# A change to a kernel

A Trainium2 kernel in Tile for eight cores. Each change is traced through the code before it is run; then its result is given, and at the end why.

## The inputs

From the reference program:

~~~python
D_MODEL = 2048
BATCH = 1
SEQ = 256
DEPTH = 1
CHUNK = 64
CONV_WIDTH = 1024
CONV_K = 3
SGU_WIDTH = 1024
SGU_HEADS = 8
SGU_HEAD_DIM = SGU_WIDTH // SGU_HEADS
SGU_BLOCK = 128
N_BRANCH = 2
IN_COLS = 3 * CONV_WIDTH + 2 * SGU_WIDTH + N_BRANCH * D_MODEL
N_GROUPS = 4
EXPERTS_PER_GROUP = 4
N_EXPERTS = N_GROUPS * EXPERTS_PER_GROUP
TOP_K_INNER = 2
D_EXPERT = D_MODEL // 4
EPS = 1e-6
kernel_name = 'hybrid_shortconv_sgu_hiermoe_block'
_drawn_inputs = setup_float32
def setup_float32(seed: int = 0) -> dict:
    key = jax.random.key(0)
    ks = jax.random.split(key, 20)
    f32 = jnp.float32
    nrm = lambda k, shape, scale: jax.random.normal(k, shape, f32) * scale
    L = DEPTH
    return {
        'x': jax.random.normal(ks[0], (BATCH, SEQ, D_MODEL), f32),
        'norm_mix_g': 1.0 + nrm(ks[1], (L, D_MODEL), 0.02),
        'w_in': nrm(ks[2], (L, D_MODEL, IN_COLS), D_MODEL ** -0.5),
        'conv_w': nrm(ks[3], (L, CONV_K, CONV_WIDTH), CONV_K ** -0.5),
        'sgu_ln_g': 1.0 + nrm(ks[4], (L, SGU_WIDTH), 0.02),
        'sgu_ln_b': nrm(ks[5], (L, SGU_WIDTH), 0.02),
        'sgu_w_s': nrm(ks[6], (L, SGU_HEADS, SGU_BLOCK, SGU_BLOCK), SGU_BLOCK ** -0.5),
        'sgu_b_s': 1.0 + nrm(ks[7], (L, SGU_HEADS, SGU_BLOCK), 0.02),
        'w_up_conv': nrm(ks[8], (L, CONV_WIDTH, D_MODEL), CONV_WIDTH ** -0.5),
        'w_up_sgu': nrm(ks[9], (L, SGU_WIDTH, D_MODEL), SGU_WIDTH ** -0.5),
        'w_out': nrm(ks[10], (L, D_MODEL, D_MODEL), D_MODEL ** -0.5),
        'norm_ffn_g': 1.0 + nrm(ks[11], (L, D_MODEL), 0.02),
        'w_router_group': nrm(ks[12], (L, D_MODEL, N_GROUPS), D_MODEL ** -0.5),
        'b_router_group': nrm(ks[13], (L, N_GROUPS), 0.01),
        'w_router_expert': nrm(ks[14], (L, D_MODEL, N_EXPERTS), D_MODEL ** -0.5),
        'b_router_expert': nrm(ks[15], (L, N_EXPERTS), 0.01),
        'w_exp_gate': nrm(ks[16], (L, N_EXPERTS, D_MODEL, D_EXPERT), D_MODEL ** -0.5),
        'w_exp_up': nrm(ks[17], (L, N_EXPERTS, D_MODEL, D_EXPERT), D_MODEL ** -0.5),
        'w_exp_down': nrm(ks[18], (L, N_EXPERTS, D_EXPERT, D_MODEL), D_EXPERT ** -0.5),
        'norm_final_g': 1.0 + nrm(ks[19], (D_MODEL,), 0.02),
    }
def setup_float32(seed=0):
    import zlib
    import numpy as np
    out = dict(_drawn_inputs(seed))
    spreads = {}
    factors = {'sgu_ln_g': 8.0,
     'sgu_ln_b': 8.0,
     'sgu_b_s': 5.62,
     'norm_ffn_g': 3.001,
     'b_router_group': 8.0,
     'b_router_expert': 8.0,
     'norm_final_g': 2.91}
    for name, (base, spread) in spreads.items():
        noise = np.random.default_rng([zlib.crc32(name.encode()), seed]).standard_normal(out[name].shape)
        drawn = base * np.exp(spread * noise) if base else spread * noise
        out[name] = __import__('jax').numpy.asarray(drawn.astype(out[name].dtype))
    for name, factor in factors.items():
        out[name] = (out[name] * factor).astype(out[name].dtype)
    return out
def setup_inputs():
    return {k: jnp.asarray(v).astype(jnp.bfloat16) for k, v in setup_float32(0).items()}
~~~

## The kernel

This version passes the check below.

~~~python
import concourse.bass as bass
import concourse.tile as tile
from concourse import mybir
BF = mybir.dt.bfloat16
F16 = mybir.dt.float16
YSC = 2.0 ** -5
F32 = mybir.dt.float32
OP = mybir.AluOpType
AF = mybir.ActivationFunctionType
AX = mybir.AxisListType
ALL = ("core_a", "core_b", "hbm")
GROUPS = [list(range(8))]
EPS = 1e-6
D = 2048
C = 64
SQD = float(D) ** 0.5
WINDOW = 4
def input_shard_spec():
    return {
        "w_up_conv": (None, None, ALL),
        "w_up_sgu": (None, None, ALL),
        "w_out": (None, None, ALL),
        "norm_ffn_g": (None, ALL),
        "w_router_group": (None, ALL, None),
        "w_router_expert": (None, ALL, None),
        "w_exp_gate": (None, ALL, None, None),
        "w_exp_up": (None, ALL, None, None),
        "w_exp_down": (None, ALL, None, None),
        "norm_final_g": (ALL,),
    }
def kernel(tc, ins, outs):
    nc = tc.nc
    V, S, G, T, SP = nc.vector, nc.scalar, nc.gpsimd, nc.tensor, nc.sync
    out = outs[0]
    x = ins["x"][0]
    w_in = ins["w_in"][0]
    SYNC = mybir.DependencyInfo(mybir.DependencyClass.Sync, mybir.DependencyReason.DATA)
    from contextlib import ExitStack
    with ExitStack() as es:
        es.enter_context(nc.allow_non_contiguous_dma(reason="small parameters"))
        P1 = es.enter_context(tc.sbuf_pool(name="main", bufs=1))
        PS = es.enter_context(tc.psum_pool(name="ps", bufs=8))
        def sb(shape, dt, name, tag=None):
            return P1.tile(shape, dt, name=name, tag=tag or name)
        def bank(name, dt=F32):
            return PS.tile([128, 512] if dt == F32 else [128, 1024], dt, name=name, tag="bank")
        sp_pid = SP.partition_id()
        v_pid = V.partition_id()
        es.enter_context(tc.manual_schedule())
        wrm = sb([128, 512], BF, "wrm", "us")
        V.memset(wrm[:], 0.0)
        def keep_warm(n):
            p = bank("idle")
            for _ in range(n):
                T.matmul(p[:], wrm[:, 0:128], wrm[:], start=True, stop=True)
        keep_warm(11)
        warm = sb([128, 2], F32, "warm")
        V.memset(warm[:], 0.0)
        S.activation(warm[:, 1:2], warm[:, 0:1], AF.Gelu_apprx_tanh)
        dio = sb([128, 128], mybir.dt.int32, "dio")
        G.iota(dio[:], [[1, 128]], base=0, channel_multiplier=-1)
        diof = sb([128, 128], F32, "diof")
        V.tensor_copy(diof[:], dio[:])
        idf = sb([128, 128], F32, "idf")
        V.tensor_scalar(idf[:], diof[:], 0.0, None, OP.is_equal)
        idb = sb([128, 128], BF, "idb")
        V.tensor_copy(idb[:], idf[:])
        idh = sb([128, 128], F16, "idh")
        V.tensor_copy(idh[:], idf[:])
        utri = sb([128, 128], BF, "utri")
        V.tensor_scalar(utri[:], diof[:], 0.0, None, OP.is_gt)
        onesf = sb([128, 128], F32, "onesf")
        V.memset(onesf[:], 1.0)
        onesb = sb([128, 128], BF, "onesb")
        V.memset(onesb[:], 1.0)
        io64i = sb([128, C], mybir.dt.int32, "io64i")
        G.iota(io64i[:], [[1, C]], base=1, channel_multiplier=0)
        io64 = sb([128, C], F32, "io64")
        V.tensor_copy(io64[:], io64i[:])
        tie = sb([128, 4, 4], F32, "tie")
        V.memset(tie[:], 1.2e-38)
        for e in range(4):
            V.memset(tie[:, e, e:e + 1], 1e38)
            if e:
                V.memset(tie[:, e, 0:e], 0.0)
        tbl = sb([128, 8], F32, "tbl")
        V.memset(tbl[:, 0:4], YSC)
        V.memset(tbl[:, 4:8], 0.0)
        msk = sb([128, 2], F32, "msk")
        V.tensor_copy(msk[:, 0:1], tbl[:, bass.ds(v_pid, 1)])
        V.tensor_scalar(msk[:, 1:2], msk[:, 0:1], -1.0, YSC, OP.mult, OP.add)
        inflight = []
        def load(dst, src):
            i = SP.dma_start(out=dst, in_=src)
            if len(inflight) >= WINDOW:
                tc.add_manual_dep(i.ins, inflight[-WINDOW].ins.name, SYNC, reason="window")
            inflight.append(i)
        q4 = sp_pid & 3
        t4 = sp_pid >> 2
        qg = G.partition_id() & 3
        gmr = sb([16, 128], BF, "gmr")
        G.dma_start(out=gmr[:], in_=ins["norm_mix_g"][0].rearrange("(k p) -> k p", p=128))
        wsi = sb([128, 2, 128], BF, "wsi")
        G.dma_start(out=wsi[:], in_=ins["sgu_w_s"][0].rearrange("h i j -> i h j")[:, bass.ds(qg * 2, 2), :])
        lnb = sb([1, 256], BF, "lnb")
        G.dma_start(out=lnb[:], in_=ins["sgu_ln_b"][:, bass.ds(qg * 256, 256)])
        bsr = sb([1, 2, 128], BF, "bsr")
        G.dma_start(out=bsr[:], in_=ins["sgu_b_s"][:, bass.ds(qg * 2, 2), :])
        prm = sb([4, 256], BF, "prm")
        G.dma_start(out=prm[0:3, :], in_=ins["conv_w"][0][:, bass.ds(qg * 256, 256)])
        G.dma_start(out=prm[3:4, :], in_=ins["sgu_ln_g"][:, bass.ds(qg * 256, 256)])
        x_sb = sb([128, 2, D], BF, "x_sb")
        for hf in range(2):
            for blk in range(2):
                load(x_sb[:, blk, hf * 1024:hf * 1024 + 1024], x[blk * 128:(blk + 1) * 128, hf * 1024:hf * 1024 + 1024])
        w_pk = w_in.rearrange("(k p) c -> p k c", p=128)
        win = {}
        for nm, off in (("A", 1024 + t4 * 3072), ("B", 2048 + t4 * 1024), ("C", 0)):
            win[nm] = sb([128, 16, 256], BF, "win_" + nm)
            for q in range(4):
                load(win[nm][:, q * 4:q * 4 + 4, :], w_pk[:, q * 4:q * 4 + 4, bass.ds(q4 * 256 + off, 256)])
        wg_gate = []
        for j, off in enumerate((7168, 5120)):
            t = sb([128, 16, 256], BF, f"win_g{j}")
            wg_gate.append(t)
            for q in range(4):
                load(t[:, q * 4:q * 4 + 4, :], w_pk[:, q * 4:q * 4 + 4, bass.ds(sp_pid * 256 + off, 256)])
        wupc = sb([128, 8, 256], BF, "wupc")
        wups = sb([128, 8, 256], BF, "wups")
        for t, key in ((wups, "w_up_sgu"), (wupc, "w_up_conv")):
            for q in range(2):
                load(t[:, q * 4:q * 4 + 4, :], ins[key][0].rearrange("(k p) c -> p k c", p=128)[:, q * 4:q * 4 + 4, :])
        wout = sb([128, 16, 256], BF, "wout")
        for q in range(4):
            load(wout[:, q * 4:q * 4 + 4, :],
                 ins["w_out"][0].rearrange("(k p) c -> p k c", p=128)[:, q * 4:q * 4 + 4, :])
        wexp = {}
        for nm, key in (("g", "w_exp_gate"), ("u", "w_exp_up")):
            for e in range(2):
                wexp[nm, e] = sb([128, 16, 512], BF, f"we_{nm}{e}")
            for q in range(8):
                for e in range(2):
                    load(wexp[nm, e][:, q * 2:q * 2 + 2, :],
                         ins[key][0, e].rearrange("(k p) f -> p k f", p=128)[:, q * 2:q * 2 + 2, :])
        mhalf = sb([128, 2], F32, "mhalf")
        V.memset(mhalf[:], -0.5)
        def rpow(dst, ssum, eps, n=2):
            t = sb([128, n], F32, dst.tensor.name + "_v")
            V.tensor_scalar(t[:], ssum, eps, None, OP.add)
            G.tensor_tensor(dst, t[:], mhalf[:, 0:n], OP.pow)
        st_l = sb([128, 8, 12], F32, "st_l")
        ys_l = sb([128, 8, 2, 256], F16, "ys_l")
        mo_l = sb([128, 2080], F32, "mo_l")
        m_l = mo_l[:, 0:2048].bitcast(F16).rearrange("p (b r d t) -> p b r d t", b=2, r=8, d=2)
        o_l = mo_l[:].rearrange("p (b r c) -> p b r c", b=2, r=8)
        lg_l = sb([128, 8, 42], F32, "lg_l")
        ysf = ys_l[:].rearrange("p a b c -> p (a b c)").bitcast(BF)
        y_l = [ysf[:, j * 1024:j * 1024 + 1024].rearrange("p (r c) -> p r c", r=8) for j in range(2)]
        y_x = [ysf[:, j:j + 2048].rearrange("p (r c) -> p r c", r=8) for j in (2048, 0, 2048)]
        o_x = sb([128, 2, 8, 130], F32, "o_x")
        h_l = o_x[:].rearrange("p b r c -> p (b r c)")[:, 0:2048].bitcast(BF).rearrange("p (b r c) -> p b r c", b=2, r=8)
        cc = es.enter_context(tc.collective(
            replica_groups=GROUPS, sems=17,
            shared_outs=[st_l[:], ys_l[:], mo_l[:], lg_l[:], o_x[:]]))
        semi = iter(cc.sems)
        def send(dst, src, pat="R p f -> S p R f", **kw):
            s = next(semi)
            kw = kw or dict(repeat=pat)
            inc = cc.remote_dma_broadcast_einops(dst, src, remote_sem=s, **kw)
            return lambda: cc.wait_inc(s, inc, acquire=[dst])
        junk = sb([128, 1024], BF, "junk")
        junk2 = sb([128, 1024], BF, "junk2", "hres")
        ssx = sb([128, 2, 2], F32, "ssx")
        ssx2 = sb([128, 2], F32, "ssx2")
        rs = sb([128, 2], F32, "rs")
        xs = x_sb[:].bitcast(F16)
        xo = sb([128, 2, 256], BF, "xo")
        for hf in range(2):
            cols = slice(hf * 1024, hf * 1024 + 1024)
            S.activation(junk[:], x_sb[:, 0, cols], AF.Square, accum_out=ssx[:, 0, hf:hf + 1])
            V.scalar_tensor_tensor(junk2[:], x_sb[:, 1, cols], 1.0, x_sb[:, 1, cols], OP.mult, OP.mult,
                                   accum_out=ssx[:, 1, hf:hf + 1])
        S.copy(xo[:], x_sb[:, :, bass.ds(S.partition_id() * 256, 256)])
        V.scalar_tensor_tensor(ssx2[:], ssx[:, :, 0], D * EPS, ssx[:, :, 1], OP.add, OP.add)
        G.tensor_tensor(rs[:], ssx2[:], mhalf[:], OP.pow)
        z = sb([128, 2, 258], F32, "z")
        G.memset(z[:, :, 0:2], 0.0)
        gmix = sb([128, 16], F32, "gmix")
        pgm = bank("pgm", BF)
        T.transpose(pgm[:, 0:16], gmr[:], idb[0:16, 0:16])
        V.tensor_scalar(gmix[:], pgm[:, 0:16], SQD, None, OP.mult)
        WT = sb([128, 2, 128], BF, "WT")
        Tm = sb([128, 2, 128], F32, "Tm")
        lnbb = sb([128, 256], BF, "lnbb")
        pw = bank("pw", BF)
        pT = bank("pT")
        T.matmul(pT[:, 256:512], onesb[0:1, :], lnb[:], start=True, stop=True)
        S.copy(lnbb[:], pT[:, 256:512])
        for hd in range(2):
            T.transpose(pw[:, hd * 128:hd * 128 + 128], wsi[:, hd, :], idb[:])
        S.copy(WT[:].rearrange("p h i -> p (h i)"), pw[:, 0:256])
        G.memset(WT[64:128, :, 0:64], 0.0)
        for hf in range(2):
            for blk in range(2):
                cols = slice(hf * 1024, hf * 1024 + 1024)
                V.tensor_scalar(xs[:, blk, cols], x_sb[:, blk, cols], rs[:, blk:blk + 1], None, OP.mult)
        keep_warm(7)
        xT = sb([128, 16, 256], F16, "xT")
        for kg in range(4):
            pt = bank("pt", F16)
            for k4 in range(4):
                k = kg * 4 + k4
                for blk in range(2):
                    T.transpose(pt[:, k4 * 256 + blk * 128:k4 * 256 + blk * 128 + 128],
                                xs[:, blk, k * 128:k * 128 + 128], idh[:])
            if kg % 2:
                for k4 in range(4):
                    k = kg * 4 + k4
                    S.activation(xT[:, k, :], pt[:, k4 * 256:k4 * 256 + 256], AF.Copy, scale=gmix[:, k:k + 1])
            else:
                V.tensor_tensor(xT[:, kg * 4:kg * 4 + 4, :], pt[:].rearrange("p (k t) -> p k t", k=4),
                                gmix[:, kg * 4:kg * 4 + 4].unsqueeze(2).to_broadcast([128, 4, 256]), OP.mult)
        for hd in range(2):
            hs = slice(hd * 128, hd * 128 + 128)
            T.matmul(pT[:, hs], lnbb[:, hs], WT[:, hd, :], start=True, stop=False)
            T.matmul(pT[:, hs], onesb[0:1, :], bsr[:, hd, :], start=False, stop=True)
        S.activation(Tm[:].rearrange("p h i -> p (h i)"), pT[:, 0:256], AF.Copy, scale=msk[:, 1:2])
        pprm = bank("pprm", BF)
        for hd in range(2):
            T.transpose(pprm[:, hd * 4:hd * 4 + 4], prm[:, hd * 128:hd * 128 + 128], idb[0:4, 0:4])
        cwl = pprm[:, 0:8].rearrange("p (h q) -> p h q", h=2)
        lngf = sb([128, 2], F32, "lngf")
        V.tensor_scalar(lngf[:], cwl[:, :, 3], msk[:, 1:2], None, OP.mult)
        cwf = sb([128, 2, 3], F32, "cwf")
        V.tensor_scalar(cwf[:], cwl[:, :, 0:3], msk[:, 0:1], None, OP.mult)
        rows = sb([1, 532], BF, "rows")
        G.dma_start(out=rows[:, 0:256], in_=ins["norm_ffn_g"][:, :])
        G.dma_start(out=rows[:, 256:512], in_=ins["norm_final_g"][:].unsqueeze(0))
        G.dma_start(out=rows[:, 512:516], in_=ins["b_router_group"][:, :])
        G.dma_start(out=rows[:, 516:532], in_=ins["b_router_expert"][:, :])
        wr = sb([128, 2, 20], BF, "wr")
        G.dma_start(out=wr[:, :, 0:4], in_=ins["w_router_group"][0].rearrange("(k p) g -> p k g", p=128))
        G.dma_start(out=wr[:, :, 4:20], in_=ins["w_router_expert"][0].rearrange("(k p) g -> p k g", p=128))
        def proj(nm, cb, ks=range(16)):
            p = pj[nm, cb]
            for k in ks:
                T.matmul(p[:, 0:256], win[nm][:, k, cb * 128:cb * 128 + 128], xT[:, k, :], start=k == 0, stop=k == 15)
        pj = {}
        vg = sb([128, 2, 256], F32, "vg")
        cA = sb([128, 2, 256], F32, "cA", "th1")
        for cb in range(2):
            pj["A", cb] = bank(f"pA{cb}")
            proj("A", cb)
            S.activation(vg[:, cb, :], pj["A", cb][:, 0:256], AF.Gelu_apprx_tanh)
            V.tensor_copy(cA[:, cb, :], pj["A", cb][:, 0:256])
        pbc = bank("pbc")
        pbr = bank("pbr")
        T.matmul(pbc[:], onesb[0:1, :], rows[:, 0:512], start=True, stop=True)
        T.matmul(pbr[:, 0:20], onesb[0:1, :], rows[:, 512:532], start=True, stop=True)
        for j in range(2):
            T.matmul(pbr[:, 20 + j:21 + j], rows[:, j * 128:j * 128 + 128], onesb[0:1, 0:1], start=True, stop=True)
        gffn = sb([128, 256], F32, "gffn")
        gfin = sb([128, 256], F32, "gfin")
        rbf = sb([128, 22], F32, "rbf")
        S.copy(gffn[:], pbc[:, 0:256])
        S.activation(gfin[:], pbc[:, 256:512], AF.Copy, scale=SQD)
        V.tensor_copy(rbf[:], pbr[:, 0:22])
        pj["B", 0] = bank("pB0")
        proj("B", 0, range(8))
        pvT = bank("pvT")
        for blk in range(2):
            for cb in range(2):
                T.transpose(pvT[:, blk * 256 + cb * 128:blk * 256 + cb * 128 + 128],
                            vg[:, cb, blk * 128:blk * 128 + 128], idf[:])
        stt = sb([128, 12], F32, "stt")
        for blk in range(2):
            V.bn_stats(stt[:, blk * 6:blk * 6 + 6], pvT[:, blk * 256:blk * 256 + 256])
        got_st = send(st_l[:], stt[:])
        proj("B", 0, range(8, 16))
        ug = sb([128, 2, 256], F32, "ug")
        ugl = sb([128, 2, 256], F32, "ugl", "th0")
        tu = sb([128, 2, 2, 128], F32, "tu", "gl0")
        cv = sb([128, 2, 256], F32, "cv")
        mv = sb([128, 2, 2], F32, "mv")
        rstd = sb([128, 2], F32, "rstd")
        xh = sb([128, 2, 256], F16, "xh")
        nmr = sb([128, 2], F32, "nmr")
        def after_b(cb):
            p = pj["B", cb][:, 0:256]
            V.tensor_tensor(z[:, cb, 2:258], p, cA[:, cb, :], OP.mult)
            S.activation(ug[:, cb, :], p, AF.Gelu_apprx_tanh)
            S.activation(cv[:, cb, :], z[:, cb, 0:256], AF.Copy, scale=cwf[:, cb, 0:1])
            G.tensor_tensor(tu[:, cb], ug[:, cb, :].rearrange("p (b i) -> p b i", b=2),
                            Tm[:, cb, :].unsqueeze(1).to_broadcast([128, 2, 128]), OP.mult)
            V.scalar_tensor_tensor(cv[:, cb, :], z[:, cb, 1:257], cwf[:, cb, 1:2], cv[:, cb, :], OP.mult, OP.add)
            V.scalar_tensor_tensor(cv[:, cb, :], z[:, cb, 2:258], cwf[:, cb, 2:3], cv[:, cb, :], OP.mult, OP.add)
        after_b(0)
        pj["B", 1] = bank("pB1")
        proj("B", 1)
        got_st()
        for blk in range(2):
            stb = sb([128, 4, 6], F32, f"stb{blk}")
            V.tensor_copy(stb[:], st_l[:, 4:8, blk * 6:blk * 6 + 6])
            V.bn_aggr(mv[:, blk, :], stb[:].rearrange("p r s -> p (r s)"))
        rpow(rstd[:], mv[:, :, 1], EPS)
        after_b(1)
        V.scalar_tensor_tensor(nmr[:], mv[:, :, 0], -1.0, rstd[:], OP.mult, OP.mult)
        for blk in range(2):
            S.activation(xh[:, blk, :], pvT[:, blk * 256:blk * 256 + 256], AF.Identity,
                         bias=nmr[:, blk:blk + 1], scale=rstd[:, blk:blk + 1])
        for cb in range(2):
            S.activation(ugl[:, cb, :], ug[:, cb, :], AF.Copy, scale=lngf[:, cb:cb + 1])
        tuf = tu[:].rearrange("p h b i -> p h (b i)")
        for cb in range(2):
            pj["C", cb] = bank(f"pC{cb}")
            proj("C", cb)
            V.tensor_tensor(cv[:, cb, :], pj["C", cb][:, 0:256], cv[:, cb, :], OP.mult)
            V.tensor_tensor(tuf[:, cb, :], tuf[:, cb, :], cv[:, cb, :], OP.add)
        ys = sb([128, 2, 256], F16, "ys")
        for hd in range(2):
            pm = bank(f"pm{hd}")
            for blk in range(2):
                T.matmul(pm[:, blk * 128:blk * 128 + 128], xh[:, blk, hd * 128:hd * 128 + 128], WT[:, hd, :],
                         start=True, stop=True)
            V.tensor_tensor(ugl[:, hd, :], pm[:, 0:256], ugl[:, hd, :], OP.mult)
            V.tensor_tensor(ys[:, hd, :], ugl[:, hd, :], tuf[:, hd, :], OP.add)
        got_ys = send(ys_l[:], ys[:], "R p a f -> S p R a f")
        wrf = sb([128, 2, 20], F32, "wrf")
        for j in range(2):
            G.tensor_scalar(wrf[:, j, :], wr[:, j, :], rbf[:, 20 + j:21 + j], None, OP.mult)
        fl = "p c t -> p (c t)"
        pgate = [bank(f"pgate{j}") for j in range(2)]
        def gate(j, db):
            for k in range(16):
                T.matmul(pgate[j][:, db * 256:db * 256 + 256], wg_gate[j][:, k, db * 128:db * 128 + 128], xT[:, k, :],
                         start=k == 0, stop=k == 15)
        th = []
        for j, db in ((0, 0), (0, 1), (1, 0), (1, 1)):
            gate(j, db)
            if db:
                t = sb([128, 2, 256], F32, f"th{j}")
                S.activation(t[:].rearrange(fl), pgate[j][:], AF.Tanh, scale=0.5)
                th.append(t)
        dume = sb([128, 1], F32, "dume")
        S.activation(dume[:], th[1][:, 0, 0:1], AF.Exp)
        wd = {}
        for f in range(4):
            t = sb([128, 2, D], BF, f"wd{f}", ("win_A", "win_B", "win_C", "win_g0")[f])
            for e in range(2):
                wd[e, f] = t[:, e]
                load(wd[e, f], ins["w_exp_down"][0, e].rearrange("(f p) c -> f p c", p=128)[f])
        got_ys()
        pup = {}
        for blk in range(2):
            for j, wt in ((1, wups), (0, wupc)):
                p = bank(f"pup{j}{blk}")
                pup[j, blk] = p
                for db in range(2):
                    for k in range(8):
                        T.matmul(p[:, db * 128:db * 128 + 128], wt[:, k, db * 128:db * 128 + 128],
                                 ys_l[:, 4 * j + k // 2, k % 2, blk * 128:blk * 128 + 128], start=k == 0, stop=k == 7)
        keep_warm(6)
        mT = sb([128, 2, 2, 128], F16, "mT")
        ma = sb([128, 2, 2, 128], F32, "ma", "gl0")
        mb = sb([128, 2, 2, 128], F32, "mb", "gl1")
        got_m = []
        pv3 = lambda p: p[:, 0:256].rearrange("p (d t) -> p d t", d=2)
        for blk in range(2):
            tb = slice(blk * 128, blk * 128 + 128)
            V.scalar_tensor_tensor(mb[:, blk], th[0][:, :, tb], 1.0, pv3(pup[1, blk]), OP.add, OP.mult)
            V.scalar_tensor_tensor(ma[:, blk], th[1][:, :, tb], 1.0, pv3(pup[0, blk]), OP.add, OP.mult)
            V.tensor_tensor(mT[:, blk], ma[:, blk], mb[:, blk], OP.add)
            got_m.append(send(m_l[:, blk].rearrange("p r d t -> p r (d t)"), mT[:, blk].rearrange("p d t -> p (d t)")))
        hres = sb([128, 2, 256], F32, "hres")
        hb = sb([128, 2, 256], BF, "hb")
        hT = sb([128, 2, 256], F32, "hT", "th1")
        sq = sb([128, 256], BF, "sq")
        lgp = sb([128, 2, 21], F32, "lgp")
        got_h = []
        plg = bank("plg")
        po = [bank(f"po{blk}") for blk in range(2)]
        pht = [bank(f"pht{blk}") for blk in range(2)]
        def logits(blk):
            for j in range(2):
                T.matmul(plg[:, blk * 20:blk * 20 + 20], hT[:, blk, j * 128:j * 128 + 128], wrf[:, j, :],
                         start=j == 0, stop=j == 1)
            V.tensor_copy(lgp[:, blk, 0:20], plg[:, blk * 20:blk * 20 + 20])
        for blk in range(2):
            got_m[blk]()
            for k in range(16):
                T.matmul(po[blk][:, 0:256], m_l[:, blk, k // 2, k % 2, :], wout[:, k, :], start=k == 0, stop=k == 15)
            if blk:
                logits(0)
            V.scalar_tensor_tensor(hres[:, blk, :], po[blk][:, 0:256], 0.5 / YSC, xo[:, blk, :], OP.mult, OP.add)
            for j in range(2):
                T.transpose(pht[blk][:, j * 128:j * 128 + 128], hres[:, blk, j * 128:j * 128 + 128], idf[:])
            S.copy(hT[:, blk, :], pht[blk][:, 0:256])
            S.activation(sq[:], hres[:, blk, :], AF.Square, accum_out=lgp[:, blk, 20:21])
            V.tensor_tensor(hb[:, blk, :], hres[:, blk, :], gffn[:], OP.mult)
            if blk == 0:
                got_h.append(send(h_l[:, 0], hb[:, 0, :]))
        logits(1)
        keep_warm(24)
        got_lg = send(lg_l[:], lgp[:].rearrange("p b q -> p (b q)"))
        got_h.append(send(h_l[:, 1], hb[:, 1, :]))
        got_lg()
        lgs = sb([128, 2, 20], F32, "lgs")
        ss2 = sb([128, 2], F32, "ss2")
        rs2 = sb([128, 2], F32, "rs2")
        lgv = lg_l[:].rearrange("p r (b q) -> p b q r", b=2)
        V.tensor_reduce(ss2[:], lgv[:, :, 20, :], AX.X, OP.add)
        rpow(rs2[:], ss2[:], D * EPS)
        for blk in range(2):
            V.tensor_reduce(lgs[:, blk, :], lgv[:, blk, 0:20, :], AX.X, OP.add)
        L = sb([128, 2, 20], F32, "L")
        V.tensor_tensor(L[:], lgs[:], rs2[:].unsqueeze(2).to_broadcast([128, 2, 20]), OP.mult)
        V.scalar_tensor_tensor(L[:], L[:], SQD, rbf[:, 0:20].unsqueeze(1).to_broadcast([128, 2, 20]), OP.mult, OP.add)
        L10 = L[:].rearrange("p b (g e) -> p (b g) e", e=4)
        mx = sb([128, 10], F32, "mx")
        V.tensor_reduce(mx[:], L10, AX.X, OP.max)
        E = sb([128, 2, 20], F32, "E")
        E10 = E[:].rearrange("p b (g e) -> p (b g) e", e=4)
        V.tensor_tensor(E10, L10, mx[:].unsqueeze(2).to_broadcast([128, 10, 4]), OP.subtract)
        S.activation(E[:], E[:], AF.Exp)
        GT = sb([128, 10, 4, 4], F32, "GT")
        Lp = L10.unsqueeze(2).to_broadcast([128, 10, 4, 4])
        Le = L10.unsqueeze(3).to_broadcast([128, 10, 4, 4])
        V.tensor_tensor(GT[:], Lp, Le, OP.subtract)
        V.tensor_tensor(GT[:], GT[:], tie[:].unsqueeze(1).to_broadcast([128, 10, 4, 4]), OP.is_ge)
        rank = sb([128, 2, 5, 4], F32, "rank")
        V.tensor_reduce(rank[:].rearrange("p b g e -> p (b g) e"), GT[:], AX.X, OP.add)
        ohg = sb([128, 2, 4], F32, "ohg")
        V.tensor_scalar(ohg[:], rank[:, :, 0, :], 0.0, None, OP.is_equal)
        Ab = sb([128, 2, 4, 4], BF, "Ab")
        for blk in range(2):
            V.scalar_tensor_tensor(Ab[:, blk], rank[:, blk, 1:5, :], 1.5,
                                   ohg[:, blk].unsqueeze(2).to_broadcast([128, 4, 4]), OP.is_lt, OP.mult)
        A16 = Ab[:].rearrange("p b g e -> p b (g e)")
        pp = bank("pp")
        T.matmul(pp[:, 0:16], utri[:], A16[:, 0, :], start=True, stop=True)
        T.matmul(pp[:, 16:32], onesb[:], A16[:, 0, :], start=True, stop=False)
        T.matmul(pp[:, 16:32], utri[:], A16[:, 1, :], start=False, stop=True)
        for blk in range(2):
            T.matmul(pp[:, 32:48], onesb[:], A16[:, blk, :], start=blk == 0, stop=blk == 1)
        pos = sb([128, 2, 16], F32, "pos")
        V.scalar_tensor_tensor(pos[:], pp[:, 0:32].rearrange("p (b e) -> p b e", b=2), 1.0, A16, OP.add, OP.mult)
        Pob = sb([128, 2, 2, C], BF, "Pob")
        def own_onehot(src):
            V.tensor_tensor(Pob[:], io64[:].unsqueeze(1).unsqueeze(1).to_broadcast([128, 2, 2, C]),
                            src[:, :, bass.ds(v_pid * 2, 2)].unsqueeze(3).to_broadcast([128, 2, 2, C]), OP.is_equal)
            G.tensor_copy(Po[:], Pobf)
        Po = sb([128, 2, 2 * C], F32, "Po")
        Pobf = Pob[:].rearrange("p b e s -> p b (e s)")
        own_onehot(pos)
        cmax = sb([128, 1], F32, "cmax")
        V.tensor_reduce(cmax[:], pp[:, 32:48], AX.X, OP.max)
        cnt = sb([128, 1], mybir.dt.int32, "cnt")
        V.tensor_copy(cnt[:], cmax[:])
        got_h[0]()
        got_h[1]()
        x2T = sb([128, 16, 2 * C], BF, "x2T", "wupc")
        def gather():
            for kg in range(4):
                pgt = bank("pgt")
                for k4 in range(4):
                    k = kg * 4 + k4
                    for blk in range(2):
                        T.matmul(pgt[:, k4 * 128:k4 * 128 + 128], h_l[:, blk, k // 2, (k % 2) * 128:(k % 2) * 128 + 128],
                                 Pobf[:, blk, :], start=blk == 0, stop=blk == 1)
                if kg % 2:
                    V.tensor_copy(x2T[:, kg * 4:kg * 4 + 4, :], pgt[:].rearrange("p (k s) -> p k s", k=4))
                else:
                    S.copy(x2T[:, kg * 4:kg * 4 + 4, :], pgt[:].rearrange("p (k s) -> p k s", k=4))
        gather()
        RW = sb([128, 2, 3], F32, "RW")
        ws = sb([128, 2], F32, "ws")
        pgs = sb([128, 2], F32, "pgs")
        V.tensor_reduce(pgs[:], E[:, :, 0:4], AX.X, OP.add)
        WE = sb([128, 2, 16], F32, "WE")
        V.tensor_tensor(WE[:], A16, E[:, :, 4:20], OP.mult)
        V.tensor_reduce(ws[:], WE[:], AX.X, OP.add)
        V.tensor_tensor(ws[:], ws[:], pgs[:], OP.mult)
        V.reciprocal(ws[:], ws[:])
        V.tensor_tensor(RW[:, :, 1:3], WE[:, :, bass.ds(v_pid * 2, 2)], ws[:].unsqueeze(2).to_broadcast([128, 2, 2]), OP.mult)
        V.tensor_copy(RW[:, :, 0], rs2[:])
        Pall2 = sb([128, 2, 2, 16, C], BF, "Pall2", "win_g1")
        Pall = Pall2[:, 0]
        GtX = Pall2[:, 1].rearrange("p b e s -> p (b e s)").rearrange("p (b r t) -> p b r t", b=2, r=8)
        Gt = sb([128, 2, 8, 128], BF, "Gt", "xT")
        def all_onehots(src):
            for blk in range(2):
                V.tensor_tensor(Pall[:, blk], io64[:].unsqueeze(1).to_broadcast([128, 16, C]),
                                src[:, blk, :].unsqueeze(2).to_broadcast([128, 16, C]), OP.is_equal)
        def transpose_onehots(dst):
            for blk in range(2):
                pgT = bank("pgT", BF)
                for r in range(8):
                    T.transpose(pgT[:, r * 128:r * 128 + 128],
                                Pall[:, blk, 2 * r:2 * r + 2, :].rearrange("p e s -> p (e s)"), idb[:])
                S.copy(dst[:, blk], pgT[:].rearrange("p (r t) -> p r t", r=8))
        all_onehots(pos)
        rss = sb([128, 3], F32, "rss")
        tg = sb([128, 512], F32, "tg", "th0")
        hid = sb([128, 512], BF, "hid", "hidb")
        def gate_up(hT_, gt_):
            pge = bank("pge")
            pue = bank("pue")
            for k in range(16):
                for e in range(2):
                    T.matmul(pge[e * 64:e * 64 + 64, :], x2T[:, k, e * C:e * C + C], wexp["g", e][:, k, :],
                             start=k == 0, stop=k == 15)
            psl = bank("psl")
            for blk in range(2):
                T.matmul(psl[:, 0:3], Po[:, blk, :], RW[:, blk, :], start=blk == 0, stop=blk == 1)
            V.tensor_scalar(rss[:, 0:1], psl[:, 0:1], 0.5 * SQD, None, OP.mult)
            V.tensor_tensor(rss[:, 1:2], rss[:, 0:1], psl[:, 0:1], OP.mult)
            for e in range(2):
                q = slice(e * 64, e * 64 + 64)
                V.scalar_tensor_tensor(rss[q, 2:3], rss[q, 1:2], SQD, psl[q, 1 + e:2 + e], OP.mult, OP.mult)
            S.activation(tg[:], pge[:], AF.Tanh, scale=rss[:, 0:1])
            V.scalar_tensor_tensor(tg[:], tg[:], 1.0, pge[:], OP.add, OP.mult)
            transpose_onehots(gt_)
            for k in range(16):
                for e in range(2):
                    T.matmul(pue[e * 64:e * 64 + 64, :], x2T[:, k, e * C:e * C + C], wexp["u", e][:, k, :],
                             start=k == 0, stop=k == 15)
            for hf in range(2):
                cs2 = slice(hf * 256, hf * 256 + 256)
                V.scalar_tensor_tensor(hid[:, cs2], pue[:, cs2], rss[:, 2:3], tg[:, cs2], OP.mult, OP.mult)
                phT = bank("phT", BF)
                for f in range(2):
                    T.transpose(phT[:, f * 128:f * 128 + 128], hid[:, hf * 256 + f * 128:hf * 256 + f * 128 + 128], idb[:])
                (V.tensor_copy if hf else S.copy)(hT_[:, hf * 2:hf * 2 + 2, :],
                                                  phT[:, 0:256].rearrange("p (f s) -> p f s", f=2))
        hidT = sb([128, 4, 128], BF, "hidT")
        gate_up(hidT, Gt)
        def wcols(e, f, j):
            hf, rq = j // 2, j % 2
            return wd[e, f].rearrange("p (r h c) -> p r h c", r=8, h=2)[:, rq * 4:rq * 4 + 4, hf, :]
        yo = sb([128, 2, 8, 128], BF, "yo", "wups")
        def down(hT_, on_half):
            py = [bank(f"py{j}") for j in range(4)]
            for f in range(4):
                for j in range(4):
                    for e in range(2):
                        T.matmul(py[j][e * 64:e * 64 + 64, :], hT_[:, f, e * 64:e * 64 + 64], wcols(e, f, j),
                                 start=f == 0, stop=f == 3)
            for hf in range(2):
                for rq in range(2):
                    on_half(hf, rq, py[hf * 2 + rq][:].rearrange("p (r c) -> p r c", r=4))
        posx = sb([128, 2, 16], F32, "posx")
        obx = sb([128, 2, 130], F32, "obx", "vg")
        hidX = sb([128, 4, 128], BF, "hidX", "mT")
        yx = yo[:].rearrange("p a r c -> p (a r c)").rearrange("p (r a c) -> p r a c", r=8, a=2)
        def more(p):
            V.tensor_scalar(posx[:], pos[:], float(-C * p), None, OP.add)
            own_onehot(posx)
            gather()
            all_onehots(posx)
            gate_up(hidX, GtX)
            def put(hf, rq, src):
                (V.tensor_copy if rq else S.copy)(yx[:, rq * 4:rq * 4 + 4, hf, :], src)
            down(hidX, put)
            send(y_x[p - 1], yx.rearrange("p r a c -> p r (a c)"), rearrange="R P S F -> S P R F")()
            for blk in range(2):
                pz = bank("pz")
                for r in range(8):
                    T.matmul(pz[:, 0:256], GtX[:, blk, r, :], y_x[p - 1][:, r, :], start=r == 0, stop=r == 7)
                V.tensor_tensor(hres[:, blk, :], pz[:, 0:256], hres[:, blk, :], OP.add)
        got_y = []
        def put(hf, rq, src):
            (V.tensor_copy if rq else S.copy)(yo[:, hf, rq * 4:rq * 4 + 4, :], src)
            if rq:
                got_y.append(send(y_l[hf], yo[:, hf], rearrange="R P S F -> S P R F"))
        down(hidT, put)
        ob = sb([128, 2, 130], F32, "ob")
        pacc = {}
        got_o = []
        for hf in range(2):
            for blk in range(2):
                pacc[blk, hf] = bank(f"pacc{blk}{hf}")
                T.matmul(pacc[blk, hf][:, 0:128], idf[:], hres[:, blk, hf * 128:hf * 128 + 128], start=True, stop=False)
        for hf in range(2):
            got_y[hf]()
            for blk in range(2):
                p = pacc[blk, hf][:, 0:128]
                for r in range(8):
                    T.matmul(p, Gt[:, blk, r, :], y_l[hf][:, r, :], start=False, stop=r == 7)
                V.tensor_tensor(ob[:, blk, hf * 64:hf * 64 + 64].bitcast(BF), p, gfin[:, hf * 128:hf * 128 + 128], OP.mult)
                S.activation(sq[:, 0:128], p, AF.Square, accum_out=ob[:, blk, 128 + hf:129 + hf])
                if hf:
                    got_o.append(send(o_l[:, blk], ob[:, blk, :]))
        for hf in range(2):
            for blk in range(2):
                V.tensor_copy(hres[:, blk, hf * 128:hf * 128 + 128], pacc[blk, hf][:, 0:128])
        nmax = nc.values_load(cnt[0:1, 0:1], engines=[mybir.EngineType.PE, mybir.EngineType.DVE,
                                                      mybir.EngineType.Activation, mybir.EngineType.Pool],
                              min_val=0, max_val=256)
        with tc.If(nmax > C):
            for blk in range(2):
                got_o[blk]()
            more(1)
            with tc.If(nmax > 2 * C):
                more(2)
                with tc.If(nmax > 3 * C):
                    more(3)
            got_x = []
            G.memset(obx[:, :, 129:130], 0.0)
            for blk in range(2):
                V.tensor_tensor(obx[:, blk, 0:128].bitcast(BF), hres[:, blk, :], gfin[:], OP.mult)
                S.activation(sq[:], hres[:, blk, :], AF.Square, accum_out=obx[:, blk, 128:129])
                got_x.append(send(o_x[:, blk], obx[:, blk, :]))
            for blk in range(2):
                got_x[blk]()
                V.tensor_copy(o_l[:, blk], o_x[:, blk])
        fss = sb([128, 2], F32, "fss")
        rsf = [sb([128, 1], F32, f"rsf{blk}") for blk in range(2)]
        ofin = sb([128, 2, 8, 256], BF, "ofin", "we_g0")
        for blk in range(2):
            got_o[blk]()
            V.tensor_reduce(fss[:, blk:blk + 1], o_l[:, blk, :, 128:130], AX.XY, OP.add)
            rpow(rsf[blk][:], fss[:, blk:blk + 1], D * EPS, 1)
            dst = out[0, blk * 128:blk * 128 + 128, :].rearrange("p (r c) -> p r c", r=8)
            for h in range(2):
                a, b, c = h * 4, h * 4 + 3, h * 4 + 4
                V.tensor_scalar(ofin[:, blk, a:b, :], o_l[:, blk, a:b, 0:128].bitcast(BF), rsf[blk][:], None, OP.mult)
                S.activation(ofin[:, blk, b:c, :], o_l[:, blk, b:c, 0:128].bitcast(BF), AF.Copy, scale=rsf[blk][:])
                SP.dma_start(out=dst[:, a:c, :], in_=ofin[:, blk, a:c, :])
~~~

## The check

Each version is built for the chip and then run in the instruction-level simulator with its race detector on. The run must end, and the outputs must be finite and agree with the reference within bounds. A version can fail by a data race, a semaphore race, a deadlock, NaN or inf, wrong values, a read of memory that it has not written, or a refusal by the build. The simulator fills memory that was never written with NaN and refuses most reads of bytes that still belong to an earlier tile. Tile gives a tile its slot at its first write; tiles of one tag take their slots in the order in which the code first writes them, while other ready work may be reordered; a deadlock over slots is found when the kernel is built.

## Change 1, to the kernel above

~~~diff
--- before.py
+++ after.py
@@ -1,6 +1,8 @@
 import concourse.bass as bass
 import concourse.tile as tile
 from concourse import mybir
+from concourse.libnrt import PhysicalAddress
+from concourse.replica_groups import get_dma_mask_from_physical, logical_to_physical_core_id
 BF = mybir.dt.bfloat16
 F16 = mybir.dt.float16
 YSC = 2.0 ** -5
@@ -44,6 +46,7 @@
             return P1.tile(shape, dt, name=name, tag=tag or name)
         def bank(name, dt=F32):
             return PS.tile([128, 512] if dt == F32 else [128, 1024], dt, name=name, tag="bank")
+        pid = nc.partition_id()
         sp_pid = SP.partition_id()
         v_pid = V.partition_id()
         es.enter_context(tc.manual_schedule())
@@ -160,7 +163,7 @@
         o_x = sb([128, 2, 8, 130], F32, "o_x")
         h_l = o_x[:].rearrange("p b r c -> p (b r c)")[:, 0:2048].bitcast(BF).rearrange("p (b r c) -> p b r c", b=2, r=8)
         cc = es.enter_context(tc.collective(
-            replica_groups=GROUPS, sems=17,
+            replica_groups=GROUPS, sems=18,
             shared_outs=[st_l[:], ys_l[:], mo_l[:], lg_l[:], o_x[:]]))
         semi = iter(cc.sems)
         def send(dst, src, pat="R p f -> S p R f", **kw):
@@ -348,7 +351,9 @@
             t = sb([128, 2, D], BF, f"wd{f}", ("win_A", "win_B", "win_C", "win_g0")[f])
             for e in range(2):
                 wd[e, f] = t[:, e]
-                load(wd[e, f], ins["w_exp_down"][0, e].rearrange("(f p) c -> f p c", p=128)[f])
+            for cs in ((slice(0, 1024), slice(1024, 2048)) if f == 3 else (slice(0, 2048),)):
+                for e in range(2):
+                    load(wd[e, f][:, cs], ins["w_exp_down"][0, e].rearrange("(f p) c -> f p c", p=128)[f][:, cs])
         got_ys()
         pup = {}
         for blk in range(2):
@@ -540,14 +545,18 @@
         yo = sb([128, 2, 8, 128], BF, "yo", "wups")
         def down(hT_, on_half):
             py = [bank(f"py{j}") for j in range(4)]
-            for f in range(4):
+            for f in range(3):
                 for j in range(4):
                     for e in range(2):
                         T.matmul(py[j][e * 64:e * 64 + 64, :], hT_[:, f, e * 64:e * 64 + 64], wcols(e, f, j),
-                                 start=f == 0, stop=f == 3)
-            for hf in range(2):
-                for rq in range(2):
-                    on_half(hf, rq, py[hf * 2 + rq][:].rearrange("p (r c) -> p r c", r=4))
+                                 start=f == 0, stop=False)
+            for rq in range(2):
+                for hf in range(2):
+                    j = hf * 2 + rq
+                    for e in range(2):
+                        T.matmul(py[j][e * 64:e * 64 + 64, :], hT_[:, 3, e * 64:e * 64 + 64], wcols(e, 3, j),
+                                 start=False, stop=True)
+                    on_half(hf, rq, py[j][:].rearrange("p (r c) -> p r c", r=4))
         posx = sb([128, 2, 16], F32, "posx")
         obx = sb([128, 2, 130], F32, "obx", "vg")
         hidX = sb([128, 4, 128], BF, "hidX", "mT")
@@ -559,7 +568,7 @@
             all_onehots(posx)
             gate_up(hidX, GtX)
             def put(hf, rq, src):
-                (V.tensor_copy if rq else S.copy)(yx[:, rq * 4:rq * 4 + 4, hf, :], src)
+                (V.tensor_copy if hf else S.copy)(yx[:, rq * 4:rq * 4 + 4, hf, :], src)
             down(hidX, put)
             send(y_x[p - 1], yx.rearrange("p r a c -> p r (a c)"), rearrange="R P S F -> S P R F")()
             for blk in range(2):
@@ -569,13 +578,12 @@
                 V.tensor_tensor(hres[:, blk, :], pz[:, 0:256], hres[:, blk, :], OP.add)
         got_y = []
         def put(hf, rq, src):
-            (V.tensor_copy if rq else S.copy)(yo[:, hf, rq * 4:rq * 4 + 4, :], src)
+            (V.tensor_copy if hf else S.copy)(yo[:, hf, rq * 4:rq * 4 + 4, :], src)
             if rq:
                 got_y.append(send(y_l[hf], yo[:, hf], rearrange="R P S F -> S P R F"))
         down(hidT, put)
         ob = sb([128, 2, 130], F32, "ob")
         pacc = {}
-        got_o = []
         for hf in range(2):
             for blk in range(2):
                 pacc[blk, hf] = bank(f"pacc{blk}{hf}")
@@ -588,17 +596,41 @@
                     T.matmul(p, Gt[:, blk, r, :], y_l[hf][:, r, :], start=False, stop=r == 7)
                 V.tensor_tensor(ob[:, blk, hf * 64:hf * 64 + 64].bitcast(BF), p, gfin[:, hf * 128:hf * 128 + 128], OP.mult)
                 S.activation(sq[:, 0:128], p, AF.Square, accum_out=ob[:, blk, 128 + hf:129 + hf])
-                if hf:
-                    got_o.append(send(o_l[:, blk], ob[:, blk, :]))
+        so = [next(semi), next(semi)]
+        for arm in tc.SwitchCoreId([mybir.EngineType.Pool]):
+            base = arm.logical - arm.logical % 8
+            phys = [logical_to_physical_core_id(base + r, arm.node_id_4, trn_type="TRN2") for r in range(8)]
+            to = PhysicalAddress.from_phys(phys[0], node_id=arm.node_id_4)
+            masks = [get_dma_mask_from_physical(p, phys[0]) for p in phys]
+            me = arm.logical % 8
+            for blk in range(2):
+                cc.remote_dma(o_l[:, blk, me, :], ob[:, blk, :], remote_sem=so[blk], pid=to.pnc,
+                              routing_id=to.rid, dma_engine_mask=masks[me])
+            if me == 0:
+                for blk in range(2):
+                    cc.wait_inc(so[blk], sum(bin(m).count("1") for m in masks), acquire=[o_l[:, blk]])
+        fss = sb([128, 2], F32, "fss")
+        rsf = [sb([128, 1], F32, f"rsf{blk}") for blk in range(2)]
+        ofin = sb([128, 2, 8, 256], BF, "ofin", "wout")
+        def final(src):
+            for blk in range(2):
+                V.tensor_reduce(fss[:, blk:blk + 1], src[:, blk, :, 128:130], AX.XY, OP.add)
+                rpow(rsf[blk][:], fss[:, blk:blk + 1], D * EPS, 1)
+                dst = out[0, blk * 128:blk * 128 + 128, :].rearrange("p (r c) -> p r c", r=8)
+                for h in range(2):
+                    a, b, c = h * 4, h * 4 + 3, h * 4 + 4
+                    V.tensor_scalar(ofin[:, blk, a:b, :], src[:, blk, a:b, 0:128].bitcast(BF), rsf[blk][:], None, OP.mult)
+                    S.activation(ofin[:, blk, b:c, :], src[:, blk, b:c, 0:128].bitcast(BF), AF.Copy, scale=rsf[blk][:])
+                    SP.dma_start(out=dst[:, a:c, :], in_=ofin[:, blk, a:c, :])
+        with tc.If(pid == 0):
+            final(o_l)
         for hf in range(2):
             for blk in range(2):
                 V.tensor_copy(hres[:, blk, hf * 128:hf * 128 + 128], pacc[blk, hf][:, 0:128])
-        nmax = nc.values_load(cnt[0:1, 0:1], engines=[mybir.EngineType.PE, mybir.EngineType.DVE,
+        nmax = nc.values_load(cnt[0:1, 0:1], engines=[mybir.EngineType.PE, mybir.EngineType.DVE, mybir.EngineType.SP,
                                                       mybir.EngineType.Activation, mybir.EngineType.Pool],
                               min_val=0, max_val=256)
         with tc.If(nmax > C):
-            for blk in range(2):
-                got_o[blk]()
             more(1)
             with tc.If(nmax > 2 * C):
                 more(2)
@@ -612,17 +644,4 @@
                 got_x.append(send(o_x[:, blk], obx[:, blk, :]))
             for blk in range(2):
                 got_x[blk]()
-                V.tensor_copy(o_l[:, blk], o_x[:, blk])
-        fss = sb([128, 2], F32, "fss")
-        rsf = [sb([128, 1], F32, f"rsf{blk}") for blk in range(2)]
-        ofin = sb([128, 2, 8, 256], BF, "ofin", "we_g0")
-        for blk in range(2):
-            got_o[blk]()
-            V.tensor_reduce(fss[:, blk:blk + 1], o_l[:, blk, :, 128:130], AX.XY, OP.add)
-            rpow(rsf[blk][:], fss[:, blk:blk + 1], D * EPS, 1)
-            dst = out[0, blk * 128:blk * 128 + 128, :].rearrange("p (r c) -> p r c", r=8)
-            for h in range(2):
-                a, b, c = h * 4, h * 4 + 3, h * 4 + 4
-                V.tensor_scalar(ofin[:, blk, a:b, :], o_l[:, blk, a:b, 0:128].bitcast(BF), rsf[blk][:], None, OP.mult)
-                S.activation(ofin[:, blk, b:c, :], o_l[:, blk, b:c, 0:128].bitcast(BF), AF.Copy, scale=rsf[blk][:])
-                SP.dma_start(out=dst[:, a:c, :], in_=ofin[:, blk, a:c, :])
+            final(o_x)
~~~

### Trace

1. Hunks in order.
 - Two imports.
 - `pid = nc.partition_id()`.
 - `sems=17` becomes 18.
 - `wd` loads: both `e` per `f`, with `f == 3` cut into columns 0:1024 and 1024:2048.
 - `down`: `f` 0..2 first, then `f` 3 bank by bank with `rq` outer.
 - Both `put` functions choose the engine by `hf`.
 - The `o_l` broadcasts and `got_o` go. A `SwitchCoreId` block on Pool sends `ob` to logical core 0 of the group and waits there on `so`.
 - `final` is a function; `ofin` moves from tag `we_g0` to `wout`; `If(pid == 0): final(o_l)`.
 - `nmax` is also loaded on SP.
 - The overflow block loses its `got_o` waits and its copy to `o_l`, and ends in `final(o_x)`.

2. Semaphore count. `send` draws st, ys, m0, m1, h0, lg, h1, y0, y1: nine. `so` draws two, making 11. `more(1..3)` draws three, making 14, and the two `o_x` sends make 16. Before the change the `o_l` sends took the two that `so` takes, also 16, against 17. `iter(cc.sems)` needs at least 16, so 18 does not run dry.

3. Down loads. For `f = 3`, does each column slice hold what its consumer reads? `wcols` views the 2048 columns as r=8, h=2, c=128 and takes `rq*4:rq*4+4`. With rq = 0 that is r 0..3, columns 0..1023; with rq = 1, columns 1024..2047. The slices match, and both e are loaded for each slice. For f = 0..2 the slice is the full row. The tiles keep their tags and first-write order win_A, win_B, win_C, win_g0. `load` still waits on the DMA four back, an earlier one, so no cycle forms.

4. Accumulation in `down`. First trip f=0, j=0: e=0 writes partitions 0-63 of py0 with start, e=1 writes 64-127 with start. These are quadrants 0-1 and 2-3. The Trainium skill's PSUM page says `first_mm` clears the bank only on the quadrants written, so the two groups do not disturb each other. Middle trip f=1: start False, accumulates. Last f=3: j visits 0, 2, 1, 3, each with both e and `stop=True`, then `on_half` reads that bank. The banks differ, so PE writing py2 while S reads py0 is not a collision. Every j gets f = 0..3 exactly once.

5. `put` order: (hf,rq) = (0,0) S, (1,0) V, (0,1) S then send y0, (1,1) V then send y1. At the third call yo[:,0] has r 0..3 and 4..7 written; at the fourth, yo[:,1] has. `got_y` is appended for hf 0 and then 1, as the consumer indexes it. In `more`, yx gets all four blocks before its send. ScalarE and VectorE may both read PSUM and write SBUF.

6. The new send. `ob[:, blk, :]` is [128,130] F32; `o_l[:, blk, me, :]` is [128,130] F32. Are both written parts complete? hf = 0 and hf = 1 write columns 0:64 and 64:128 as bitcast BF, and accumulators 128 and 129. The switch stands after both hf loops, so all 130 columns have writers. `ob` is not rewritten later.

7. Is core 0's `mo_l` free when another core writes it? `o_l` overlays `m_l`. Core 0 reads `m_l` in the `po` matmuls; its hres, logits and y send follow from them. Core me forms `ob` from pacc after `got_y[0]` and `got_y[1]`, which need core 0's y sends. So every remote write comes after core 0's last read of `m_l`. The `m_l` arrivals are also closed, by `got_m`.

8. The wait. Each core sends one DMA per blk with `masks[me]` to `so[blk]`. Core 0 waits for the sum of popcounts of the eight masks. If one engine posts one increment, the count is met only when all eight cores have landed, so no subset can meet it. How `remote_dma` counts is in no printed line; the Trainium skill does say that an SDMA engine's increment lands after that engine's data. Each blk has its own semaphore and it is used once. Cores 1..7 have no increments and no waits on it.

9. Deadlock? Pool on core 0 blocks until seven peers send. Each peer needs y from core 0, whose sends precede the switch in program order. Core 0 issues its own two sends before its waits. No cycle.

10. Reads in `final(o_l)`. `V.tensor_reduce` on `o_l[:, blk, :, 128:130]` follows Pool's wait with `acquire=[o_l[:, blk]]`. The read runs only under `pid == 0`. The wait runs only where `me == 0`, so with one group of eight the two conditions name the same core. No other core reads `o_l` any more.

11. `ofin` slot. `wout` is 16·256·2 = 8192 B; `ofin` is 2·8·256·2 = 8192 B. The last reader of `wout` is the `po` matmul, long before. The move is needed: `more` reads `wexp["g", 0]` after the first `final`, and `we_g0` is now left intact. There is no growth. `rpow` draws `rsf0_v` twice, one per `final`; the first's last reader is Pool's pow, earlier in program order.

12. Overflow block without `got_o`. `more(1)` sends to `y_x[0]`, elements 2048..4095, while `y_l` occupies 0..2047, so it meets no live reader. `more(2)` writes 0..2047; its sender has received `y_x[0]` from every core, and each core's `y_x[0]` matmuls come after its pacc matmuls on PE, which complete in program order. `o_x` overlays `h_l`, whose gather in `more(1)` likewise precedes that core's `y_x[0]`. That the local y broadcast has been read before `yx` rewrites `yo` rests on Tile tracking the DMA's source read, unseen here.

13. Is that block entered? 256 tokens with two of 16 experts gives a mean of 32. Router weights are random and the biases are around 0.08 against logits of a few units, so exceeding 64 is improbable. `nmax` is built from routing common to all cores, so they would agree. SP now has `nmax` for the stores in `final(o_x)`.

14. Who writes `out`? Previously each core stored all 256 rows; now in the usual case only core 0 does. Whether the check reads the other cores' copies stands in no printed line. The former eight identical full stores, with no partition by core, fit a replicated result of which one copy is enough. If all copies were examined, seven would be unwritten.

15. Weighing. Indices, accumulation groups, slots and ordering hold along the usual path. The riskiest new access is the peers' write into core 0's `o_l`, closed by `got_y[hf]()` before `ob` and by `cc.wait_inc(so[blk], ...)` before the reduce. What remains open is `out` on cores 1..7 and the increment count of `remote_dma`. A pass is the likelier forecast.

Verdict before the run: it passes the check (chance of passing: 68 in 100).

### Result

The version passed the check.

## Why change 1 passed

A near version deadlocked:

~~~text
concourse.bass_interp.DeadlockException: Deadlock detected!
Tile ofin_2286 (needed by I-2287, BassTileConditionalBlock from kernel.py::625) is waiting for a slot of tag 'we_g0' of pool 'main' (bufs=1); all of that tag's slots are held by we_g0_219.
If the tiles on a line above must be live at the same time, raise bufs= for their tag or give some of them another tag.
Core 0, ins I-2308, InstTensorCopy from kernel.py::629 deadlocked waiting for instruction I-2287, BassTileConditionalBlock from kernel.py::625 to start in instruction I-2308
[cut]
~~~

From that version to this one:

~~~diff
--- before.py
+++ after.py
@@ -612,5 +612,5 @@
         fss = sb([128, 2], F32, "fss")
         rsf = [sb([128, 1], F32, f"rsf{blk}") for blk in range(2)]
-        ofin = sb([128, 2, 8, 256], BF, "ofin", "we_g0")
+        ofin = sb([128, 2, 8, 256], BF, "ofin", "wout")
         def final(src):
             for blk in range(2):
@@ -628,5 +628,5 @@
             for blk in range(2):
                 V.tensor_copy(hres[:, blk, hf * 128:hf * 128 + 128], pacc[blk, hf][:, 0:128])
-        nmax = nc.values_load(cnt[0:1, 0:1], engines=[mybir.EngineType.PE, mybir.EngineType.DVE,
+        nmax = nc.values_load(cnt[0:1, 0:1], engines=[mybir.EngineType.PE, mybir.EngineType.DVE, mybir.EngineType.SP,
                                                       mybir.EngineType.Activation, mybir.EngineType.Pool],
                               min_val=0, max_val=256)
~~~

The easiest place to break was the slot of `ofin`. The change makes its first write happen inside `with tc.If(pid == 0): final(o_l)`, ahead of `with tc.If(nmax > C)`. `more(1)` in that later block calls `gate_up`, whose matmuls read `wexp["g", e][:, k, :]`, so the tile of tag `we_g0` is live until then.

The near version kept `ofin` on `we_g0`, with one buffer. The message says the conditional block waits for that slot, "held by we_g0_219", and that an InstTensorCopy waits for the block to start. Counted from the second hunk's header, line 629 is `V.tensor_copy(hres[...], pacc[...])`, which `more` needs. The release therefore lies behind the block that wants the slot.

The rule comes from the message and the stated Tile behaviour: a slot is granted at first write, and is free only after the old tile's accessors.

`"wout"` breaks the cycle. Its last reader is the `po` matmul, well before, and its size equals that of `ofin`: 16·256·2 = 2·8·256·2 = 8192 bytes. In the kernel before the change, `ofin` on `we_g0` was safe because its first write came after the overflow block.

The other differing line, SP in `values_load`, serves `SP.dma_start` in `final(o_x)`. No message speaks of it; it is not run alone. The build refused the near version, so nothing of it reached a chip.

The trace in hindsight. Step 11 decided it: it says the `ofin` move is needed because `more` reads `wexp["g", 0]` after the first `final`. It did not name the slot deadlock.

Step 8, "Cores 1..7 have no increments": one arm announces a count, and the join pads the other arms up to the largest.

Step 9, "Pool on core 0 blocks until seven peers send": `cc.wait_inc` by default executes nothing and holds no engine; later users of `o_l[:, blk]` wait.

Step 10, "follows Pool's wait": there is no such instruction; the `tensor_reduce` itself waits for the count. Its "The wait runs only where `me == 0`" fails with it: a reader after the join waits for the largest count over the arms, whichever arm its core took.

Steps 8, 12 and 14 left the `remote_dma` count, source tracking and `out` on cores 1..7 open. The pass settles the count and, if the overflow block was not entered, that the check accepts core 0 alone storing `out`. Step 13's small overflow chance is a guess.

To carry over. When a tile that borrows another tile's single-buffer tag gets an earlier first write, check that every reader of the old tile, including those in a later conditional block, stands before that write.
